# A change to a kernel

A Trainium2 kernel in Tile. Each change is traced through the code before it is run; then its result is given, and at the end why.

## The inputs

From the reference program:

~~~python
D_MODEL = 1024
BATCH = 1
SEQ = 256
DEPTH = 2
DA_HEADS = 4
DA_HEAD_DIM = 64
DA_WIDTH = DA_HEADS * 2 * DA_HEAD_DIM
MLA_HEADS = 4
MLA_Q_RANK = 256
MLA_KV_RANK = 128
MLA_NOPE_DIM = 64
MLA_ROPE_DIM = 32
MLA_V_DIM = 128
ROPE_THETA = 10000.0
AB_IN_WIDTH = 3 * DA_WIDTH + MLA_Q_RANK + MLA_KV_RANK + MLA_ROPE_DIM
AB_MIX_WIDTH = DA_WIDTH + MLA_HEADS * MLA_V_DIM
DIL_HEADS = 16
DIL_HEAD_DIM = 64
DIL_PATTERNS = ((128, 1), (512, 4), (2048, 16))
DIL_Q_BLOCK = 64
Q_BLOCK = 128
MOE_GROUPS = 4
MOE_EXPERTS_PER_GROUP = 8
MOE_EXPERTS = MOE_GROUPS * MOE_EXPERTS_PER_GROUP
MOE_TOP_K = 2
MOE_HIDDEN = 512
MOE_BLOCK = 256
N_EVEN = (DEPTH + 1) // 2
N_ODD = DEPTH // 2
DEEPNORM_ALPHA = (2 * DEPTH) ** 0.25
DEEPNORM_BETA = (8 * DEPTH) ** -0.25
NORM_EPS = 1e-5
kernel_name = 'hybrid_diff_mla_dilated_hmoe_encoder'
_drawn_inputs = setup_inputs
def setup_inputs(seed: int = 0) -> dict:
    key = jax.random.key(seed)
    ks = iter(jax.random.split(key, 32))
    def nrm(shape, scale):
        return jax.random.normal(next(ks), shape, jnp.float32) * scale
    def gain(shape):
        return 1.0 + nrm(shape, 0.02)
    d = D_MODEL
    dil_w = DIL_HEADS * DIL_HEAD_DIM
    return {
        'x': nrm((BATCH, SEQ, d), 1.0),
        'w_in_ab': nrm((N_EVEN, d, AB_IN_WIDTH), d ** -0.5),
        'lam_q1': nrm((N_EVEN, DA_HEAD_DIM), 0.1),
        'lam_k1': nrm((N_EVEN, DA_HEAD_DIM), 0.1),
        'lam_q2': nrm((N_EVEN, DA_HEAD_DIM), 0.1),
        'lam_k2': nrm((N_EVEN, DA_HEAD_DIM), 0.1),
        'diff_norm_g': gain((N_EVEN, 2 * DA_HEAD_DIM)),
        'mla_q_norm_g': gain((N_EVEN, MLA_Q_RANK)),
        'w_uq': nrm((N_EVEN, MLA_Q_RANK, MLA_HEADS * (MLA_NOPE_DIM + MLA_ROPE_DIM)), MLA_Q_RANK ** -0.5),
        'mla_kv_norm_g': gain((N_EVEN, MLA_KV_RANK)),
        'w_ukv': nrm((N_EVEN, MLA_KV_RANK, MLA_HEADS * (MLA_NOPE_DIM + MLA_V_DIM)), MLA_KV_RANK ** -0.5),
        'w_out_ab': nrm((N_EVEN, AB_MIX_WIDTH, d), AB_MIX_WIDTH ** -0.5 * DEEPNORM_BETA),
        'w_in_c': nrm((N_ODD, d, 3 * dil_w), d ** -0.5),
        'w_out_c': nrm((N_ODD, dil_w, d), dil_w ** -0.5 * DEEPNORM_BETA),
        'ln_mix_g': gain((DEPTH, d)),
        'ln_mix_b': nrm((DEPTH, d), 0.02),
        'moe_w_group': nrm((DEPTH, d, MOE_GROUPS), d ** -0.5),
        'moe_b_group': nrm((DEPTH, MOE_GROUPS), 0.01),
        'moe_w_route': nrm((DEPTH, d, MOE_EXPERTS), d ** -0.5),
        'moe_b_route': nrm((DEPTH, MOE_EXPERTS), 0.01),
        'moe_w_gate': nrm((DEPTH, MOE_EXPERTS, d, MOE_HIDDEN), d ** -0.5),
        'moe_w_up': nrm((DEPTH, MOE_EXPERTS, d, MOE_HIDDEN), d ** -0.5),
        'moe_w_down': nrm((DEPTH, MOE_EXPERTS, MOE_HIDDEN, d), MOE_HIDDEN ** -0.5 * DEEPNORM_BETA),
        'ln_ffn_g': gain((DEPTH, d)),
        'ln_ffn_b': nrm((DEPTH, d), 0.02),
    }
def setup_inputs(seed=0):
    import zlib
    import numpy as np
    out = dict(_drawn_inputs(seed))
    spreads = {}
    factors = {'lam_k2': 4.88,
     'diff_norm_g': 24.793,
     'mla_q_norm_g': 8.0,
     'mla_kv_norm_g': 8.0,
     'moe_b_group': 30.519,
     'moe_b_route': 15.868}
    for name, (base, spread) in spreads.items():
        noise = np.random.default_rng([zlib.crc32(name.encode()), seed]).standard_normal(out[name].shape)
        drawn = base * np.exp(spread * noise) if base else spread * noise
        out[name] = __import__('jax').numpy.asarray(drawn.astype(out[name].dtype))
    for name, factor in factors.items():
        out[name] = (out[name] * factor).astype(out[name].dtype)
    return out
~~~

## The kernel

This version passes the check below. Parts that the changes do not touch are left out, as marked.

~~~python
import math
from contextlib import ExitStack
import concourse.bass as bass
import concourse.tile as tile
from concourse import mybir
from concourse._compat import with_exitstack
F32 = mybir.dt.float32
F32R = mybir.dt.float32r
BF16 = mybir.dt.bfloat16
I32 = mybir.dt.int32
AF = mybir.ActivationFunctionType
OP = mybir.AluOpType
AX = mybir.AxisListType
PSUM = bass.MemoryType.PSUM
D = 1024
T = 256
KK = D // 128
HID = 512
GROUPS = 4
PER_GROUP = 8
EXPERTS = GROUPS * PER_GROUP
CAP = 64
SMALL = 32
FIXED = 4
HEAVY = 4
SORTED = EXPERTS - FIXED
BLOCKS = [(2, i) for i in range(0, FIXED + HEAVY, 2)]
BLOCKS += [(4, i) for i in range(FIXED + HEAVY, EXPERTS, 4)]
MAX_EXTRA = (2 * T) // (SMALL + 1)
ALPHA = (2 * 2) ** 0.25
EPS = 1e-5
LAM_INIT = 0.8 - 0.6 * math.exp(-0.3 * 0)
NEG = -1.0e30
RING = 16
PT_BUFS = 3
E_BUFS = 5
WH_BUFS = 3
LOOP_AFTER = len(BLOCKS) - 2
PIECE = 2048
AHEAD = 99
CLOCK = 60
EARLY = 5, 7
WO_ORDER = (0, 4, 1, 5, 2, 6, 3, 7), tuple(range(8))
CLOCK_START = 32
CLOCK_NEXT = 60
CLOCK_LAST = 18
DA_SLOPES = [(2.0 ** (-8.0 / 4)) ** (i + 1) for i in range(4)]
DIL_SLOPES = [(2.0 ** (-8.0 / 16)) ** (i + 1) for i in range(16)]
DA_SCALE = 64.0 ** -0.5
MLA_SCALE = 96.0 ** -0.5
DIL_SCALE = 64.0 ** -0.5
C_ID, C_COS, C_IOTA, C_D32, C_LT8, C_END = 0, 128, 384, 448, 480, 544
@with_exitstack
def trunk(ctx, tc, xT_d, x_d, wab_d, wla_d, wuq_d, wukv_d, woab_d, wc_d, wocd, wr_d, rb_d, gate_d, up_d, down_d,
          pv_d, lnrow_d, lam_d, const_d, tri_d, strip_d, out_d):
    nc = tc.nc
    cst = ctx.enter_context(tc.tile_pool(name="cst", bufs=1))
    ring = ctx.enter_context(tc.tile_pool(name="ring", bufs=RING))
    keep = ctx.enter_context(tc.tile_pool(name="keep", bufs=1))
    small = ctx.enter_context(tc.tile_pool(name="small", bufs=2))
    ps = ctx.enter_context(tc.tile_pool(name="ps", bufs=8, space=PSUM))
    def bank(name):
        return ps.tile([128, 512], F32, tag="bank", name=name)
    def piece(src, name):
        t = ring.tile([128, PIECE], F32, tag="w", name=name)
        nc.sync.dma_start(t, src)
        return t
    def piece_parts(parts, name):
        t = ring.tile([128, PIECE], F32, tag="w", name=name)
        for o, src in parts:
            nc.sync.dma_start(t[:, o:o + src.shape[-1]], src)
        return t
    def copy(i, out, in_):
        if i % 2:
            nc.scalar.activation(out, in_, AF.Copy)
        else:
            nc.vector.tensor_copy(out, in_)
    eps = cst.tile([128, 1], F32, name="eps")
    nc.vector.memset(eps, EPS)
    ones_b = cst.tile([128, 128], BF16, name="ones_b")
    nc.vector.memset(ones_b, 1.0)
    ones_f = cst.tile([128, 128], F32, name="ones_f")
    nc.vector.memset(ones_f, 1.0)
    nc.scalar.preload_act_table_set("natural_log_exp_and_others")
    def keep_clock(b, n):
        for i in range(n):
            nc.tensor.matmul(b[:, 0:128], lhsT=ones_b, rhs=ones_b, start=True, stop=True)
    keep_clock(bank("clk0"), CLOCK_START)
    xT = ring.tile([128, KK, T], F32, tag="w", name="xT0")
    la_w = [ring.tile([128, PIECE], F32, tag="w", name=f"wla{j}") for j in range(2)]
    for a, n in ((0, 1), (1, 1), (2, 2), (4, 2), (6, 2)):
        nc.sync.dma_start(xT[:, a:a + n], xT_d[:, a:a + n])
        o = a % 4 * 448
        nc.sync.dma_start(la_w[a // 4][:, o:o + n * 448], wla_d[:, a * 448:(a + n) * 448])
    pv = cst.tile([128, pv_d.shape[1]], F32, name="pv")
    nc.sync.dma_start(pv, pv_d)
    con = cst.tile([128, C_END], F32, name="con")
    tri = small.tile([128, 128], F32, name="tri_f", bufs=1)
    rb = cst.tile([128, 2, 36], F32, name="rb")
    wr = cst.tile([128, 2, KK, 36], F32, name="wr")
    xn_res = keep.tile([128, 2, D], F32, tag="x", name="x0")
    def load_late():
        nc.sync.dma_start(tri, tri_d)
        nc.sync.dma_start(rb, rb_d.partition_broadcast(128))
        nc.sync.dma_start(wr, wr_d)
        for c in range(2):
            nc.sync.dma_start(xn_res[:, c], x_d[c])
# ... lines 108 to 112 left out
    tri_b = cst.tile([128, 128], BF16, name="tri_b")
    def rstd_of(out, mean_sq, n):
        nc.scalar.activation(out, mean_sq, AF.Ln, bias=eps)
        nc.scalar.activation(out, out, AF.Exp, scale=-0.5)
    marks = {}
    def bias_strip(b, which):
        with ExitStack() as order:
            if "made" in marks:
                order.enter_context(tc.issue_after(marks["made"].ins))
            marks["strip"] = nc.gpsimd.dma_start(b, strip_d[which])
        return b
    def softmax_rows(pool, score, strip, scale, name):
        e = pool.tile([128, 2, T], F32, tag="e", name="e" + name, bufs=E_BUFS)
        st = pool.tile([128, 4], F32, tag="st", name="st" + name, bufs=8)
        if strip is not None:
            t = e
            for c in range(2):
                o = 128 - 128 * c
                nc.vector.tensor_tensor_reduce(t[:, c], score[:, c * T:(c + 1) * T], strip[:, o:o + T], 1.0, 0.0,
                                               OP.add, OP.max, st[:, c:c + 1])
        else:
            t = score.rearrange("p (c k) -> p c k", c=2)
            nc.vector.tensor_reduce(st[:, 0:2], t, axis=AX.X, op=OP.max)
        nc.vector.tensor_scalar(st[:, 0:2], st[:, 0:2], -scale, None, op0=OP.mult)
        for c in range(2):
            marks["exp"] = nc.scalar.activation(e[:, c], t[:, c], AF.Exp, bias=st[:, c:c + 1], scale=scale,
                                                accum_out=st[:, 2 + c:3 + c])
        return e, st
    def transposed(pool, p, name, i):
        pt = bank("pt" + name)
        ptv = pt.rearrange("p (k q) -> p k q", k=2)
        for c in range(2):
            for k in range(2):
                nc.tensor.transpose(ptv[:, k, c * 128:(c + 1) * 128], p[:, c, k * 128:(k + 1) * 128], ident)
        s = pool.tile([128, 2, T], F32, tag="pT", name="pT" + name, bufs=PT_BUFS)
        copy(i, s, ptv)
        return s
    def split_into(parts, src, low=nc.vector):
        high = nc.scalar.activation(parts[0], src, AF.Copy)
        marks["split"] = high, low.tensor_tensor(parts[1], src, parts[0].bitcast(F32), op=OP.subtract)
    def split(pool, src, name):
        parts = [pool.tile([128] + list(src.shape[1:]), F32R, tag=t, name=name + t, bufs=WH_BUFS) for t in ("wh", "wl")]
        split_into(parts, src)
        return parts
    def mm3(out, lhs, rhs, first, last):
        nc.tensor.matmul(out, lhsT=lhs[0], rhs=rhs[0], start=first, stop=False)
        nc.tensor.matmul(out, lhsT=lhs[0], rhs=rhs[1], start=False, stop=False)
        nc.tensor.matmul(out, lhsT=lhs[1], rhs=rhs[0], start=False, stop=last)
    class Jobs:
        def __init__(self):
            self.todo, self.made = [], []
        def put(self, prep, run):
            self.todo.append((prep, run))
        def next(self):
            while len(self.made) < 2 and self.todo:
                prep, run = self.todo.pop(0)
                self.made.append((prep(), run))
            made, run = self.made.pop(0)
            run(made)
    class OutProj:
        def __init__(self, pool, o, w_tiles, order):
            self.pool, self.o, self.w, self.order = pool, o, w_tiles, order
            self.acc, self.done = None, [[0, 0], [0, 0]]
        def prep(self, kk):
            i = self.order.index(kk)
            v = self.w[i // 2][:, i % 2 * 1024:i % 2 * 1024 + 1024]
            return [split(self.pool, v[:, h * 512:(h + 1) * 512], f"wo{kk}{h}") for h in range(2)]
        def prep_piece(self, j):
            parts = [ring.tile([128, PIECE], F32R, tag="w", name=f"wo{j}{n}") for n in "hl"]
            with tc.issue_after(marks["exp"].ins):
                for i in range(4):
                    split_into([p[:, i * 512:(i + 1) * 512] for p in parts], self.w[j][:, i * 512:(i + 1) * 512],
                               nc.gpsimd)
            return {self.order[2 * j + k]: [[p[:, (2 * k + h) * 512:(2 * k + h + 1) * 512] for p in parts] for h in range(2)]
                    for k in range(2)}
        def run(self, kk, w, cs=(0, 1), hs=(0, 1)):
            if self.acc is None:
                self.acc = [[bank(f"mix{c}{h}") for h in range(2)] for c in range(2)]
            for c in cs:
                sl = slice(c * 128, (c + 1) * 128)
                for h in hs:
                    n = self.done[c][h]
                    mm3(self.acc[c][h], [p[:, kk, sl] for p in self.o], w[h], n == 0, n == KK - 1)
                    self.done[c][h] += 1
        def keep_last(self, kks, ws):
            self.last = [(kk, ws[kk]) for kk in kks]
            return self
        def finish(self, c, h):
            for kk, w in self.last:
                self.run(kk, w, (c,), (h,))
            return self.acc[c][h]
    def load_rows(which):
        gb = keep.tile([128, 2, D], F32, tag="gb", name=f"gb{which}")
        for j in range(2):
            nc.gpsimd.dma_start(gb[:, j], lnrow_d[which, j:j + 1, :].partition_broadcast(128))
        return gb
    def moments(stt, c, which):
        mv = small.tile([128, 4], F32, tag="mv", name=f"mv{which}{c}")
        nc.vector.bn_aggr(mv[:, 0:2], stt)
        nc.vector.tensor_scalar(mv[:, 3:4], mv[:, 0:1], -1.0, None, op0=OP.mult)
        rstd_of(mv[:, 2:3], mv[:, 1:2], 1)
        nc.scalar.activation(mv[:, 3:4], mv[:, 3:4], AF.Copy, scale=mv[:, 2:3])
        return mv
    def stats(c, which):
        return small.tile([128, 2, 6], F32, tag="bn", name=f"bn{which}{c}")
    def carried(r, name):
        accs = {}
        for h in range(2):
            for c in range(2):
                accs[c, h] = bank(f"fin{name}{c}{h}")
                nc.tensor.matmul(accs[c, h], lhsT=ident, rhs=r[:, c, h * 512:(h + 1) * 512], start=True, stop=False)
        return accs
    def moments_of(accs, which):
        stt = [stats(c, which) for c in range(2)]
        mv = small.tile([128, 4, 2], F32, tag="mv2", name=f"mv2{which}")
        for h in range(2):
            for c in range(2):
                nc.vector.bn_stats(stt[c][:, h], accs[c, h])
        for c in range(2):
            nc.vector.bn_aggr(mv[:, 0:2, c], stt[c])
        rstd_of(mv[:, 2], mv[:, 1], 1)
        nc.vector.scalar_tensor_tensor(mv[:, 3], mv[:, 0], -1.0, mv[:, 2], op0=OP.mult, op1=OP.mult)
        return [[mv[:, i, c:c + 1] for i in range(4)] for c in range(2)]
    def centred(out, acc, mv):
        nc.scalar.activation(out, acc, AF.Identity, bias=mv[3], scale=mv[2])
    def scaled(out, r, mv):
        for h in range(2):
            sl = slice(h * 512, (h + 1) * 512)
            nc.vector.tensor_scalar(out[:, sl], r[:, sl], mv[:, 0:1], mv[:, 2:3], op0=OP.subtract, op1=OP.mult)
    def gcol(which, kk):
        g0 = 8 + 16 * which + kk
        return pv[:, g0:g0 + 1], pv[:, g0 + 8:g0 + 9]
    def affine_col(i, out, src, which, kk):
        g, bb = gcol(which, kk)
        if i % 2:
            nc.scalar.activation(out, src, AF.Identity, bias=bb, scale=g)
        else:
            nc.vector.tensor_scalar(out, src, g, bb, op0=OP.mult, op1=OP.add)
    def columns(out, r, c, k4, which):
        b = bank(f"tr{which}{c}{k4}")
        for k in range(4):
            kk = 4 * k4 + k
            nc.tensor.transpose(b[:, k * 128:(k + 1) * 128], r[:, c, kk * 128:(kk + 1) * 128], ident)
        nc.scalar.activation(out, b.rearrange("p (k t) -> p k t", k=4), AF.Copy)
    def affine_rows(x, gb):
        made = [nc.gpsimd.tensor_tensor(x[:, c], x[:, c], gb[:, j], op=op)
                for c in range(2) for j, op in enumerate((OP.mult, OP.add))]
        return made[0], made[2]
    def behind(later, earlier):
        tc.add_manual_dep(later.ins, earlier.ins.name,
                          mybir.DependencyInfo(mybir.DependencyClass.Sync, mybir.DependencyReason.DATA), reason="behind")
    wrb = cst.tile([128, KK, 36], F32, name="wrb")
    wsum = cst.tile([128, 72], F32, name="wsum")
    def prepare_router(layer, after):
        g0 = 8 + 32 * layer
        g, bb = [pv[:, o:o + KK][:, :, None].to_broadcast([128, KK, 36]) for o in (g0, g0 + 8)]
        with tc.issue_after(marks["strip"].ins):
            nc.gpsimd.tensor_tensor(wrb, wr[:, layer], bb, op=OP.mult)
            nc.gpsimd.tensor_tensor(wr[:, layer], wr[:, layer], g, op=OP.mult)
        with tc.issue_after(after.ins):
            if layer == 0:
                nc.vector.tensor_copy(tri_b, tri)
# ... lines 275 to 280 left out
    def mixer_norm(pool, op, x_in, r, layer):
        which = 2 * layer
        clk = bank(f"clk{layer}")
        keep_clock(clk, 1)
        lg_ps = []
        rT = [pool.tile([128, KK, 128], F32, tag=f"y{c}", name=f"rT{layer}{c}", bufs=1) for c in range(2)]
        stt = [stats(c, which) for c in range(2)]
        mvs = []
        def residual(c, h):
            sl = slice(h * 512, (h + 1) * 512)
            nc.vector.scalar_tensor_tensor(r[:, c, sl], x_in[:, c, sl], ALPHA, op.finish(c, h),
                                           op0=OP.mult, op1=OP.add)
            marks["res"] = nc.vector.bn_stats(stt[c][:, h], r[:, c, sl])
        def turned(c, k4):
            columns(rT[c][:, 4 * k4:4 * k4 + 4], r, c, k4, which)
        def logits(c, k4):
            if k4 == 0:
                lg_ps.append(bank(f"lg{layer}{c}"))
            for kk in range(4 * k4, 4 * k4 + 4):
                last = nc.tensor.matmul(lg_ps[c][:, 0:36], lhsT=rT[c][:, kk], rhs=wr[:, layer, kk],
                                        start=kk == 0, stop=kk == KK - 1)
            return last
        residual(0, 0)
        residual(0, 1)
        mvs.append(moments(stt[0], 0, which))
        turned(0, 0)
        turned(0, 1)
# ... lines 308 to 312 left out
        logits(0, 1)
        mvs.append(moments(stt[1], 1, which))
        logits(1, 0)
        return lg_ps, mvs, logits(1, 1), clk
    def halves(r, mvs, xh, xl):
        for c in range(2):
            if c == 0:
                scaled(r[:, c], r[:, c], mvs[c])
            for h in range(2):
                sl = slice(h * 512, (h + 1) * 512)
                if c:
                    with tc.issue_after(high.ins):
                        centred(r[:, c, sl], r[:, c, sl], [mvs[c][:, i:i + 1] for i in range(4)])
                high = nc.scalar.activation(xh[:, c, sl], r[:, c, sl], AF.Copy)
                low = nc.gpsimd.tensor_tensor(xl[:, c, sl], r[:, c, sl], xh[:, c, sl].bitcast(F32), op=OP.subtract)
        return low
    def route(pool, lg_ps, mvs, layer):
        v = nc.vector
        def t(shape, name, dt=F32):
            return pool.tile([128] + shape, dt, tag="rt_" + name, name=f"{name}{layer}", bufs=1)
        lg, gsel, f8, r8 = t([2, 36], "lg"), t([2, 4], "gsel"), t([2, 8], "f8"), t([2, 8], "r8")
        key, cmax, gd = t([2, 32], "key"), t([2], "cmax"), t([2], "gd")
        M = t([2, 32], "M", BF16)
        rk = [bank(f"rk{layer}{c}") for c in range(2)]
        def groups(a):
            return a.rearrange("p (g e) -> p g e", g=4)
        def spread(a):
            return a[:, None, :].to_broadcast([128, 4, 8])
        def chosen(c):
            return gsel[:, c, :, None].to_broadcast([128, 4, 8])
        for c in range(2):
            mv = mvs[c]
            with tc.issue_after(marks["f8" if c else "res"].ins):
                v.scalar_tensor_tensor(lg[:, c], wsum[:, 36:72], mv[:, 0:1], lg_ps[c][:, 0:36],
                                       op0=OP.mult, op1=OP.add)
# ... lines 348 to 354 left out
            v.tensor_tensor(fs, groups(lg[:, c, 4:36]), chosen(c), op=OP.mult)
            marks["f8"] = v.tensor_reduce(f8[:, c], fs.rearrange("p g e -> p e g"), axis=AX.X, op=OP.add)
            sh = [128, 8, 8]
            x = t([8, 2, 8], "x8")
# ... lines 359 to 396 left out
        def ordered(W):
# ... lines 398 to 401 left out
            big = pool.tile([128, n, n], F32, tag="y0", name=f"big{layer}", bufs=1)
# ... lines 403 to 405 left out
            one = pool.tile([128, n, n], F32, tag="y1", name=f"one{layer}", bufs=1)
# ... lines 407 to 429 left out
            n_i = t([1], "n_i", I32)
            marks["ordered"] = v.tensor_copy(n_i, n_f)
            return ids, out, extra, lite, n_i
        return key, weights_of, ordered
    def select(pool, keys, ne, cap, name, step=2):
        sel = pool.tile([128, 2, ne, cap], F32R, tag="sel", name="sel" + name)
        for c in range(0, 2, step):
            sh = [128, step, ne, cap]
            marks["sel"] = nc.vector.tensor_tensor(sel[:, c:c + step], iota[:, None, None, 0:cap].to_broadcast(sh),
                                    keys[:, c:c + step, :, None].to_broadcast(sh), op=OP.is_equal)
        return sel.rearrange("p c e s -> p c (e s)")
    def slot_side(pool, sel, ws, ne, cap, name):
        n = ne * cap
        b = bank("slot" + name)
        for c in range(2):
            nc.tensor.matmul(b[0:n, 0:ne], lhsT=sel[:, c].bitcast(F32), rhs=ws[:, c], start=c == 0, stop=c == 1)
        for c in range(2):
            nc.tensor.transpose(b[0:n, 128 * (c + 1):128 * (c + 2)], sel[:, c].bitcast(F32), ident)
        wcol = pool.tile([128, 1], F32, tag="wcol", name="wcol" + name)
        for s in range(ne):
            nc.vector.tensor_copy(wcol[cap * s:cap * s + cap], b[cap * s:cap * s + cap, s:s + 1])
        selT = pool.tile([128, 256], F32R, tag="selT", name="selT" + name)
        nc.scalar.activation(selT[0:n], b[0:n, 128:384], AF.Copy)
        return wcol, selT, b
    def gather(xg, parts, which, sel, n, name, k2s=range(KK // 2)):
        for k2 in k2s:
            b = bank("xg" + name)
            for k in range(2):
                kk = 2 * k2 + k
                for c in range(2):
                    for j in range(2):
                        nc.tensor.matmul(b[:, k * n:(k + 1) * n], lhsT=parts[j][:, c, kk * 128:(kk + 1) * 128],
                                         rhs=sel[:, c], start=c + j == 0, stop=c + j == 2)
            for k in range(2):
                kk = 2 * k2 + k
                affine_col(k2 % 2, xg[:, kk], b[:, k * n:(k + 1) * n], which, kk)
    def hidden(pool, g_ps, u_ps, n, name):
        h = pool.tile([128, HID], F32, tag="h", name="h" + name, bufs=1)
        marks["silu"] = nc.scalar.activation(h[0:n], g_ps[0:n], AF.Silu)
        nc.vector.tensor_tensor(h[0:n], h[0:n], u_ps[0:n], op=OP.mult)
        hT = pool.tile([128, 4, 128], F32, tag="hT", name="hT" + name)
        b = bank("hT" + name)
        bv = b.rearrange("p (k s) -> p k s", k=4)
        for k in range(4):
            turn = nc.tensor.transpose(bv[:, k, 0:n], h[0:n, k * 128:(k + 1) * 128], ident[0:n, 0:n])
        nc.vector.tensor_copy(hT[:, :, 0:n], bv[:, :, 0:n])
        return hT, turn
    def combine(pool, y_ps, side, n, r, name, first=False, accs=None):
        wcol, selT, _ = side
        yh = pool.tile([128, 2, 512], F32R, tag="y0", name="yh" + name, bufs=1)
        yl = pool.tile([128, 2, 512], F32R, tag="y1", name="yl" + name, bufs=1)
        for h in range(2):
            last = nc.scalar.activation(yh[0:n, h], y_ps[h][0:n], AF.Copy, scale=wcol[0:n])
            nc.vector.scalar_tensor_tensor(yl[0:n, h], y_ps[h][0:n], wcol[0:n], yh[0:n, h].bitcast(F32),
                                           op0=OP.mult, op1=OP.subtract)
# ... lines 485 to 499 left out
    moe_w = [{}, {}]
    def load_block(ws, layer, p, upto=99, ids=None):
        w = ws.setdefault(p, {})
        ne, first = BLOCKS[p]
        which = ws.setdefault(("at", p), {})
        for i in range(len(w), min(upto, 6 * ne)):
# ... lines 506 to 515 left out
            else:
                w[j, e, o] = piece(src, name)
    def expert_block(pool, layer, p, ws, xg, side, r, fetch):
        name = f"_{layer}_{p}"
        ne = BLOCKS[p][0]
# ... lines 521 to 547 left out
    def extra_block(pool, layer, parts, key, W, extra, lite, r):
        name = f"_x{layer}"
        v = nc.vector
        oh = pool.tile([128, 32], F32, tag="x_oh", name="x_oh")
        v.tensor_scalar(oh, extra, 0.0, None, op0=OP.is_gt)
        v.tensor_tensor(oh, oh, desc32, op=OP.mult)
        dm = pool.tile([128, 2], F32, tag="x_dm", name="x_dm")
        v.tensor_reduce(dm[:, 0:1], oh, axis=AX.X, op=OP.max)
        v.tensor_scalar(oh, oh, dm[:, 0:1], None, op0=OP.is_equal)
        eid = pool.tile([128, 1], I32, tag="x_eid", name="x_eid")
        v.tensor_scalar(eid, dm[:, 0:1], -1.0, float(EXPERTS), op0=OP.mult, op1=OP.add)
        ohb = oh[:, None, :].to_broadcast([128, 2, 32])
        pr = pool.tile([128, 2, 2, 32], F32, tag="x_pr", name="x_pr")
        v.tensor_tensor(pr[:, 0], key, ohb, op=OP.mult)
        v.tensor_tensor(pr[:, 1], W, ohb, op=OP.mult)
        col = pool.tile([128, 2, 2, 1], F32, tag="x_col", name="x_col")
        v.tensor_reduce(col, pr, axis=AX.X, op=OP.add)
        rem = pool.tile([128, 32], F32, tag="x_rem", name="x_rem")
# ... lines 566 to 575 left out
        xg = pool.tile([128, KK, CAP], F32, tag="x_xg", name="x_xg", bufs=1)
        gather(xg, parts, 2 * layer, sel, CAP, name)
        def piece(src, q):
            w = pool.tile([128, 1024], F32, tag=f"y{q % 2}", name="x_w", bufs=1)
            nc.gpsimd.dma_start(w, src[layer, bass.ds(e, 1), :, q * 1024:(q + 1) * 1024].rearrange("o p n -> (o p) n"))
            return w
# ... lines 582 to 597 left out
    def moe(layer, acc, x_in, xn, after):
        with tc.tile_pool(name=f"moe{layer}", bufs=2) as pool:
            xh = pool.tile([128, 2, D], F32R, name=f"xh{layer}", bufs=1)
            xl = keep.tile([128, 2, D], F32R, tag="xT", name=f"xl{layer}")
            if xn is None:
                xn = keep.tile([128, 2, D], F32, tag="r", name=f"r{layer}")
            lg_ps, mvs, last_lg, clk = mixer_norm(pool, acc, x_in, xn, layer)
            parts = (xh, xl)
            key, weights_of, ordered = route(pool, lg_ps, mvs, layer)
            low = halves(xn, mvs, xh, xl)
            gb = load_rows(2 * layer)
            r = xn
            ws = moe_w[layer]
            load_block(ws, layer, 0)
            W = ids = None
            for q in range(len(BLOCKS) // 2):
                name = f"_{layer}_q{q}"
                ne, first = BLOCKS[2 * q]
                cap = 128 // ne
                if first < FIXED:
                    keys = key[:, :, first:first + 2 * ne]
                else:
                    keys = keyS[:, :, first - FIXED:first - FIXED + 2 * ne]
                sel = select(pool, keys, 2 * ne, cap, name, 1 if q == 0 else 2)
                xg = keep.tile([128, KK, 4 * CAP], F32, tag=("x", "gb")[q % 2], name="xg" + name)
                def fetch(k2s):
                    gather(xg, parts, 2 * layer, sel, 4 * CAP, name, k2s)
                fetch(range(2 if q == 0 else 4))
                if q == 0:
                    with tc.issue_after(marks["sel"].ins):
                        W = weights_of()
                        ids, (keyS, WS), extra, lite, n_i = ordered(W)
                    with tc.issue_after(low.ins):
                        for first in affine_rows(r, gb):
                            behind(first, marks["ordered"])
                for p in (2 * q, 2 * q + 1):
                    if p + 1 < len(BLOCKS):
                        load_block(ws, layer, p + 1, AHEAD if p == LOOP_AFTER else 99, ids)
                    o = 128 * (p % 2)
                    at = BLOCKS[p][1]
                    def side():
                        w = W[:, :, at:at + ne] if at < FIXED else WS[:, :, at - FIXED:at - FIXED + ne]
                        return slot_side(pool, sel[:, :, o:o + 128], w, ne, cap, f"_{layer}_{p}")
                    last, accs = expert_block(pool, layer, p, ws.pop(p), xg, side, r, fetch)
                    if p == LOOP_AFTER:
                        n = nc.values_load(n_i[0:1, 0:1], min_val=0, max_val=MAX_EXTRA)
                        with tc.If(n > 0):
                            with tc.For_i(0, n):
                                extra_block(pool, layer, parts, key, W, extra, lite, r)
                        load_block(ws, layer, p + 1, 99, ids)
                if q == 0:
                    with tc.issue_after(last_lg.ins):
                        keep_clock(clk, CLOCK)
            nxt = after()
            with tc.issue_after(marks["silu"].ins):
                nc.scalar.preload_act_table_set("natural_log_exp_and_others")
        return nxt, r, accs
    def out_columns(name):
        t = [ring.tile([128, PIECE], F32R, tag="w", name=f"{name}{j}").rearrange("p (k t) -> p k t", k=KK)
             for j in range(2)]
        def put(kk, src):
            nc.scalar.activation(t[0][:, kk], src, AF.Copy)
            return nc.vector.tensor_tensor(t[1][:, kk], src, t[0][:, kk].bitcast(F32), op=OP.subtract)
        return t, put
    def qk_job(pool, jobs, x, w, keep_, key, j, scale, name, made=None):
        v = made or w.rearrange("p (k n) -> p k n", k=KK)[:, :, 128 * j:128 * j + 128]
        def prep():
            if made:
                return [[p[:, 8 * j + 4 * i:8 * j + 4 * i + 4] for p in made] for i in range(2)]
            return [split(pool, v[:, 4 * i:4 * i + 4], f"{name}h{i}") for i in range(2)]
        def run(ws):
            if j == 0:
                keep_[key] = pool.tile([128, 2, T], F32, tag="qk", name=name, bufs=2)
            b = bank(name)
            for kk in range(KK):
                mm3(b[:, 0:T], [p[:, kk % 4] for p in ws[kk // 4]], [p[:, kk] for p in x], kk == 0, kk == KK - 1)
            if j:
                with tc.issue_after(marks["hold"][-1].ins):
                    nc.vector.tensor_copy(keep_[key][:, 1], b[:, 0:T])
            else:
                nc.scalar.activation(keep_[key][:, 0], b[:, 0:T], AF.Copy, scale=scale)
        jobs.put(prep, run)
    def v_job(pool, jobs, x, w, i, out, banks, name):
        v = w.rearrange("p (k n) -> p k n", k=4)
        def prep():
            with ExitStack() as order:
                for m in marks.get("hold", ()) if i < 2 else ():
                    order.enter_context(tc.issue_after(m.ins))
                return [split(pool, v[:, k], f"{name}h{i}{k}") for k in range(2 * (i % 2), 2 * (i % 2) + 2)]
        def run(ws):
            if i == 0:
                banks.extend(bank(f"{name}{c}") for c in range(2))
            for c in range(2):
                for k in range(2):
                    kk = 2 * i + k
                    mm3(banks[c], [p[:, kk, c * 128:(c + 1) * 128] for p in x], ws[k], kk == 0, kk == KK - 1)
            if i == 3:
                for c in range(2):
                    copy(c, out[:, c], banks[c])
        jobs.put(prep, run)
    def heads_ab(pool, xT):
        lam = cst.tile([128, 2], F32, name="lam")
        lamv = pool.tile([128, 256], F32, tag="e", name="lamv", bufs=E_BUFS)
        nlam = cst.tile([128, 1], F32, name="nlam")
        dg = pool.tile([128, 1], F32, name="dg")
        nc.vector.tensor_scalar(dg, pv[:, 0:1], 1.0 - LAM_INIT, None, op0=OP.mult)
        o_parts, put_out = out_columns("oT")
        vab = keep.tile([128, 2, 2, 512], F32, tag="gb", name="vab")
        qkm = keep.tile([128, 2, 4, T], F32, tag="r", name="qkm")
        xh = ring.tile([128, KK, T], F32R, tag="w", name="xh0")
        xl = keep.tile([128, KK, T], F32R, tag="xT", name="xl0")
        x = (xh, xl)
        cqkv = [bank(f"cqkv{j}") for j in range(4)]
        for k2 in range(4):
            if k2:
                ks = slice(2 * k2, 2 * k2 + 2)
                split_into((xh[:, ks], xl[:, ks]), xT[:, ks])
            w = la_w[k2 // 2][:, k2 % 2 * 896:k2 % 2 * 896 + 896].rearrange("p (k n) -> p k n", k=2)
            for k in range(2):
                kk = 2 * k2 + k
                with ExitStack() as order:
                    if k2 == 0:
                        split_into((xh[:, kk], xl[:, kk]), xT[:, kk])
                        for m in marks["split"]:
                            order.enter_context(tc.issue_after(m.ins))
                    lp = split(pool, w[:, k], f"wlah{kk}")
                xr = [p[:, kk] for p in x]
# ... lines 725 to 731 left out
        mla = ring.tile([128, PIECE], F32, tag="w", name="mla")
# ... lines 733 to 735 left out
        def qk_jobs(h):
            w = qk_w[0] if h == 0 else piece(wab_d[h], f"wqk{h}")
            for j in range(2):
                qk_job(pool, jobs, x, w, qks, h, j, DA_SCALE, f"qk{h}{j}")
# ... lines 740 to 745 left out
        load_late()
        wo = [piece(woab_d[j], f"wo{j}") for j in range(4)]
        def diff_scores(h):
            qk = qks[h]
# ... lines 750 to 755 left out
            o = 1280 + 384 * (h % 2)
            strip = bias_strip(mla[:, o:o + 384], h)
            e1, st1 = softmax_rows(pool, sc[0], strip, 1.0, f"a{h}")
            e2, st2 = softmax_rows(pool, sc[1], strip, 1.0, f"b{h}")
            nc.vector.reciprocal(st1[:, 2:4], st1[:, 2:4])
            nc.vector.reciprocal(st2[:, 2:4], st2[:, 2:4])
# ... lines 762 to 767 left out
        def apply(pT, va, h, name):
            b = bank(name)
            for k in range(2):
                nc.tensor.matmul(b[:, 0:T], lhsT=va[:, k, h * 128:(h + 1) * 128], rhs=pT[:, k],
                                 start=k == 0, stop=k == 1)
            return b
        pts, pvs, rss = {}, {}, {}
        def diff_pv(va, h):
            pvs[h] = apply(pts[h], va, h, f"o{h}")
            sq = pool.tile([128, T], F32, tag="sq", name=f"osq{h}", bufs=2)
            nc.scalar.activation(sq, pvs[h][:, 0:T], AF.Square, scale=128.0 ** -0.5)
            rss[h] = sq
        def diff_norm(h):
            b = bank(f"oms{h}")
            nc.tensor.matmul(b[:, 0:T], lhsT=ones_f, rhs=rss[h], start=True, stop=True)
            rs = pool.tile([128, T], F32, tag="rs", name=f"ors{h}", bufs=2)
            rstd_of(rs, b[:, 0:T], T)
            nc.vector.scalar_tensor_tensor(rs, pvs[h][:, 0:T], dg, rs, op0=OP.mult, op1=OP.mult)
            return put_out(h, rs)
# ... lines 787 to 789 left out
        QM, KM = qkm[:, 0], qkm[:, 1]
        def rope(out, b, name):
            tm = ropes
            nc.vector.tensor_tensor(tm[64:96, 0], b[64:96, 0:T], cosin[64:96], op=OP.mult)
            nc.vector.tensor_tensor(tm[64:96, 1], b[96:128, 0:T], cosin[96:128], op=OP.mult)
            nc.vector.tensor_tensor(out, tm[64:96, 0], tm[64:96, 1], op=OP.add)
        def rms_cols(srcs, out, gains, name):
            b = bank(name)
            for j, s in enumerate(srcs):
                sq = pool.tile([128, T], F32, tag="sq", name=f"{name}sq{j}", bufs=2)
                nc.scalar.activation(sq, s[:, 0:T], AF.Square, scale=(128.0 * len(srcs)) ** -0.5)
                nc.tensor.matmul(b[:, 0:T], lhsT=ones_f, rhs=sq, start=j == 0, stop=j == len(srcs) - 1)
            rs = pool.tile([128, T], F32, tag="rs", name=name + "rs", bufs=2)
            rstd_of(rs, b[:, 0:T], T)
            for j, s in enumerate(srcs):
                last = nc.vector.scalar_tensor_tensor(out[j], s[:, 0:T], pv[:, gains + j:gains + j + 1], rs,
                                                      op0=OP.mult, op1=OP.mult)
            marks["rms"] = last,
        jobs.next()
        rms_cols(cq, [cqT[:, 0], cqT[:, 1]], 1, "cqms")
        rms_cols([ckv], [ckvT], 3, "ckvms")
        marks["hold"] = marks["rms"]
        rope(KM[64:96, 0], kr, "kr_t")
        for h in range(1, 4):
            nc.gpsimd.tensor_copy(KM[64:96, h], KM[64:96, 0])
        jobs.next()
        lq = lw[:, 0:1024].rearrange("p (k h n) -> p k h n", k=2, h=4)
# ... lines 817 to 830 left out
        def mla_scores(h):
            b = bank(f"scm{h}")
            for c in range(2):
                nc.tensor.matmul(b[:, c * T:(c + 1) * T], lhsT=QM[0:96, h, c * 128:(c + 1) * 128], rhs=KM[0:96, h],
                                 start=True, stop=True)
            e, st = softmax_rows(pool, b, None, MLA_SCALE, f"m{h}")
            nc.vector.reciprocal(st[:, 2:4], st[:, 2:4])
            for c in range(2):
                nc.vector.tensor_scalar(e[:, c], e[:, c], st[:, 2 + c:3 + c], None, op0=OP.mult)
            return e
        def mla_pv(h):
            b = apply(pts["m", h], vb, h, f"om{h}")
            return put_out(4 + h, b[:, 0:T])
# ... lines 844 to 849 left out
        def t_diff(h):
            pts[h] = transposed(pool, ed[h], f"d{h}", h)
        def t_mla(h):
            pts["m", h] = transposed(pool, em[h], f"m{h}", h)
        op = OutProj(pool, o_parts, wo, WO_ORDER[0])
        def out_job(kk):
            jobs.put(lambda: op.prep(kk), lambda w: op.run(kk, w))
# ... lines 857 to 888 left out
        em[2] = mla_scores(2)
        ed[3] = diff_scores(3)
        jobs.next()
        diff_pv(va, 2)
        em[3] = mla_scores(3)
        jobs.next()
        prepare_router(0, diff_norm(2))
        t_diff(3)
        t_mla(2)
        jobs.next()
        load_block(moe_w[0], 0, 0, EARLY[0])
        ws = op.prep_piece(3)
        diff_pv(va, 3)
        mla_pv(2)
        t_mla(3)
        jobs.next()
        diff_norm(3)
        jobs.next()
        mla_pv(3)
        jobs.next()
        return op.keep_last([7, 3], ws)
    def heads_c(pool, x, ws, res, gb):
        qk_w, v_w, wo, made = ws
        o_parts, put_out = out_columns("oTc")
        va = keep.tile([128, 2, D], F32, tag="gb", name="vc")
        jobs, qks = Jobs(), {}
        vbanks = [[], []]
        def qk_jobs(p):
            for j in range(2):
                qk_job(pool, jobs, x, qk_w[p], qks, p, j, DIL_SCALE, f"qkc{p}{j}",
                       None if p else made)
        def v_jobs(h):
            for i in range(4):
                v_job(pool, jobs, x, v_w[2 * h + i // 2], i, va[:, :, h * 512:(h + 1) * 512], vbanks[h], f"vc{h}")
        qk_jobs(0)
        v_jobs(0)
        for p in range(1, 4):
            qk_jobs(p)
        v_jobs(1)
        for p in range(4, 8):
            qk_jobs(p)
        op = OutProj(pool, o_parts, wo, WO_ORDER[1])
        def out_job(kk):
            jobs.put(lambda: op.prep(kk), lambda w: op.run(kk, w))
        for kk in range(6):
            out_job(kk)
        def scores(p):
            qk = qks[p]
            sc = [bank(f"scc{p}{s}") for s in range(2)]
            for c in range(2):
                for s in range(2):
                    nc.tensor.matmul(sc[s][:, c * T:(c + 1) * T],
                                     lhsT=qk[64 * s:64 * s + 64, 0, c * 128:(c + 1) * 128],
                                     rhs=qk[64 * s:64 * s + 64, 1], start=True, stop=True)
            es = []
            for s in range(2):
                hd = 2 * p + s
                strip = pool.tile([128, 384], F32, tag="strip", name=f"stripc{hd}", bufs=2)
                bias_strip(strip, 4 + hd)
                e, st = softmax_rows(pool, sc[s], strip, 1.0, f"c{hd}")
                nc.vector.reciprocal(st[:, 2:4], st[:, 2:4])
                for c in range(2):
                    nc.vector.tensor_scalar(e[:, c], e[:, c], st[:, 2 + c:3 + c], None, op0=OP.mult)
                es.append(e)
            return es
        pts = {}
        def transposes(p):
            pts[p] = [transposed(pool, es[p][s], f"c{p}{s}", s) for s in range(2)]
        def attend(p):
            b = bank(f"oc{p}")
            for k in range(2):
                for s in range(2):
                    nc.tensor.matmul(b[64 * s:64 * s + 64, 0:T], lhsT=va[:, k, 128 * p + 64 * s:128 * p + 64 * s + 64],
                                     rhs=pts[p][s][:, k], start=k == 0, stop=k == 1)
            return put_out(p, b[:, 0:T])
        es = {}
        for i in range(4):
            jobs.next()
        es[0] = scores(0)
        with tc.issue_after(marks["strip"].ins):
            for first in affine_rows(res, gb):
                behind(first, marks["hold"][1])
        jobs.next()
        jobs.next()
        for p in range(1, 8):
            jobs.next()
            if p > 1:
                transposes(p - 2)
            jobs.next()
            if p > 1:
                mark = attend(p - 2)
            es[p] = scores(p)
            if p == 3:
                for i in range(4):
                    jobs.next()
                prepare_router(1, mark)
        transposes(6)
        jobs.next()
        jobs.next()
        attend(6)
        load_block(moe_w[1], 1, 0, EARLY[1])
        ws = op.prep_piece(3)
        transposes(7)
        jobs.next()
        jobs.next()
        attend(7)
        jobs.next()
        jobs.next()
        return op.keep_last([6, 7], ws)
    with tc.tile_pool(name="mix0", bufs=1) as pool:
        acc = heads_ab(pool, xT)
    def load_c():
        qk, v = {}, []
        qk[0] = piece(wc_d[0], "wqkc0")
        made = [ring.tile([128, 2 * KK, 128], F32R, tag="w", name=f"wqkc0{n}") for n in "hl"]
        w = qk[0].rearrange("p (k n) -> p k n", k=KK)
        for j in range(2):
            for i in range(2):
                src = w[:, 4 * i:4 * i + 4, 128 * j:128 * j + 128]
                split_into([p[:, 8 * j + 4 * i:8 * j + 4 * i + 4] for p in made], src, nc.gpsimd)
        marks["made"] = marks["split"][1]
        v += [piece(wc_d[8 + i], f"wvc{i}") for i in range(2)]
        for p in range(1, 4):
# ... lines 1012 to 1015 left out
        return qk, v, [piece(wocd[j], f"woc{j}") for j in range(4)], made
    ws, x, accs = moe(0, acc, xn_res, None, load_c)
    with tc.tile_pool(name="mix1", bufs=1) as pool:
        xl = keep.tile([128, KK, T], F32R, tag="xT", name="xl1")
        xh = keep.tile([128, KK, T], F32R, tag="x", name="xh1")
        with tc.issue_after(marks["fin"].ins):
            keep_clock(bank("clkn"), CLOCK_NEXT)
        mvs = moments_of(accs, 1)
        for h in range(2):
            sl = slice(h * 512, (h + 1) * 512)
            nc.vector.tensor_scalar(x[:, 0, sl], accs[0, h], mvs[0][0], mvs[0][2], op0=OP.subtract, op1=OP.mult)
            centred(x[:, 1, sl], accs[1, h], mvs[1])
            for k2 in (2 * h, 2 * h + 1):
                b = bank(f"tr1{k2}")
                t = pool.tile([128, 2, T], F32, tag="e", name=f"xt1{k2}", bufs=E_BUFS)
                ks = slice(2 * k2, 2 * k2 + 2)
                for k in range(2):
                    kk = 2 * k2 + k
                    for c in range(2):
                        nc.tensor.transpose(b[:, k * T + c * 128:k * T + (c + 1) * 128],
                                            x[:, c, kk * 128:(kk + 1) * 128], ident)
                for k in range(2):
                    affine_col(k2, t[:, k], b[:, k * T:(k + 1) * T], 1, 2 * k2 + k)
                split_into((xh[:, ks], xl[:, ks]), t)
        marks["hold"] = marks["split"]
        acc = heads_c(pool, (xh, xl), ws, x, load_rows(1))
    _, r, accs = moe(1, acc, x, x, lambda: None)
    gb = load_rows(3)
    mvs = moments_of(accs, 3)
    for h in range(2):
        sl = slice(h * 512, (h + 1) * 512)
        for c in range(2):
            o, mv = r[:, c, sl], mvs[c]
            if (c, h) == (1, 0):
                centred(o, accs[c, h], mv)
                for j, op in enumerate((OP.mult, OP.add)):
                    nc.gpsimd.tensor_tensor(o, o, gb[:, j, sl], op=op)
            else:
                nc.vector.scalar_tensor_tensor(o, accs[c, h], mv[0], gb[:, 0, sl], op0=OP.subtract, op1=OP.mult)
                nc.vector.scalar_tensor_tensor(o, o, mv[2], gb[:, 1, sl], op0=OP.mult, op1=OP.add)
            (nc.sync, nc.scalar)[c].dma_start(out_d[c, :, sl], o)
def _shape_constants(np):
    con = np.zeros((128, C_END), np.float32)
    con[:, C_ID:C_ID + 128] = np.eye(128, dtype=np.float32)
    d = np.arange(384)[None, :] - 128 - np.arange(128)[:, None]
    n = np.zeros(d.shape, np.int64)
    for window, step in ((128, 1), (512, 4), (2048, 16)):
# ... lines 1063 to 1077 left out
def _layout(np, i):
    f = {k: np.asarray(v) for k, v in i.items()}
    def rows(w, parts):
        k = w.shape[0] // 128
        w = w.reshape(k, 128, w.shape[1])
        return np.concatenate([w[:, :, a:b] for a, b in parts], 2).transpose(1, 0, 2).reshape(128, -1)
    x = f["x"][0]
    xT = x.T.reshape(KK, 128, T).transpose(1, 0, 2)
    w = f["w_in_ab"][0]
    qk = [rows(w, [(s * 512 + 128 * h, s * 512 + 128 * h + 128) for s in (0, 1)]) for h in range(4)]
# ... lines 1088 to 1095 left out
    wukv = rows(f["w_ukv"][0], [(192 * h, 192 * h + 64) for h in range(4)]
                + [(192 * h + 64, 192 * h + 192) for h in range(4)])
    def pieces(w, order):
        return w.reshape(8, 128, D)[list(order)].reshape(4, 2, 128, D).transpose(0, 2, 1, 3).reshape(4, 128, 2048)
    w = f["w_in_c"][0]
    wc = [rows(w, [(s * 1024 + 128 * p, s * 1024 + 128 * p + 128) for s in (0, 1)]) for p in range(8)]
# ... lines 1102 to 1118 left out
    con, tri, strips = _shape_constants(np)
    named = dict(xT=xT, x=x.reshape(2, 128, D), wab=wab, wla=la, wuq=wuq, wukv=wukv, woab=pieces(f["w_out_ab"][0], WO_ORDER[0]),
                 wc=np.stack(wc), woc=pieces(f["w_out_c"][0], WO_ORDER[1]), wr=wr, rb=rb, gate=g, up=u, down=dn, pv=pv,
                 lnrow=lnrow, lam=lam, con=con, tri=tri, strips=strips)
    return {k: np.ascontiguousarray(v) for k, v in named.items()}
def kernel(**inputs):
# ... lines 1125 to 1130 left out
    for k, a in named.items():
        arrays[f"in_{k}_dram"] = a
        args.append(nc.dram_tensor(f"in_{k}_dram", a.shape, mybir.dt.from_np(a.dtype), kind="ExternalInput").ap())
    args.append(nc.dram_tensor("out_0_dram", (2, 128, D), F32, kind="ExternalOutput").ap())
    with tile.TileContext(nc) as tc:
        trunk(tc, *args)
    r = run_bass_kernel_spmd(nc, [arrays], core_ids=[0])
    return r.results[0]["out_0_dram"].reshape(1, T, D)
~~~

## The check

Each version is built for the chip and then run in the instruction-level simulator with its race detector on. The run must end, and the outputs must be finite and agree with the reference within bounds. A version can fail by a data race, a semaphore race, a deadlock, NaN or inf, wrong values, a read of memory that it has not written, or a refusal by the build. The simulator fills memory that was never written with NaN and refuses most reads of bytes that still belong to an earlier tile. Tile gives a tile its slot at its first write; tiles of one tag take their slots in the order in which the code first writes them, while other ready work may be reordered; a deadlock over slots is found when the kernel is built.

## Change 1, to the kernel above

~~~diff
--- before.py
+++ after.py
@@ -170,7 +170,8 @@
             made, run = self.made.pop(0)
             run(made)
     class OutProj:
-        def __init__(self, pool, o, w_tiles, order):
+        def __init__(self, pool, o, w_tiles, order, low=nc.gpsimd):
+            self.low = low
             self.pool, self.o, self.w, self.order = pool, o, w_tiles, order
             self.acc, self.done = None, [[0, 0], [0, 0]]
         def prep(self, kk):
@@ -182,7 +183,7 @@
             with tc.issue_after(marks["exp"].ins):
                 for i in range(4):
                     split_into([p[:, i * 512:(i + 1) * 512] for p in parts], self.w[j][:, i * 512:(i + 1) * 512],
-                               nc.gpsimd)
+                               self.low)
             return {self.order[2 * j + k]: [[p[:, (2 * k + h) * 512:(2 * k + h + 1) * 512] for p in parts] for h in range(2)]
                     for k in range(2)}
         def run(self, kk, w, cs=(0, 1), hs=(0, 1)):
@@ -201,8 +202,8 @@
             for kk, w in self.last:
                 self.run(kk, w, (c,), (h,))
             return self.acc[c][h]
-    def load_rows(which):
-        gb = keep.tile([128, 2, D], F32, tag="gb", name=f"gb{which}")
+    def load_rows(which, tag="gb"):
+        gb = keep.tile([128, 2, D], F32, tag=tag, name=f"gb{which}")
         for j in range(2):
             nc.gpsimd.dma_start(gb[:, j], lnrow_d[which, j:j + 1, :].partition_broadcast(128))
         return gb
@@ -907,7 +908,7 @@
         mla_pv(3)
         jobs.next()
         return op.keep_last([7, 3], ws)
-    def heads_c(pool, x, ws, res, gb):
+    def heads_c(pool, x, ws, res):
         qk_w, v_w, wo, made = ws
         o_parts, put_out = out_columns("oTc")
         va = keep.tile([128, 2, D], F32, tag="gb", name="vc")
@@ -927,7 +928,7 @@
         v_jobs(1)
         for p in range(4, 8):
             qk_jobs(p)
-        op = OutProj(pool, o_parts, wo, WO_ORDER[1])
+        op = OutProj(pool, o_parts, wo, WO_ORDER[1], nc.vector)
         def out_job(kk):
             jobs.put(lambda: op.prep(kk), lambda w: op.run(kk, w))
         for kk in range(6):
@@ -948,7 +949,7 @@
                 e, st = softmax_rows(pool, sc[s], strip, 1.0, f"c{hd}")
                 nc.vector.reciprocal(st[:, 2:4], st[:, 2:4])
                 for c in range(2):
-                    nc.vector.tensor_scalar(e[:, c], e[:, c], st[:, 2 + c:3 + c], None, op0=OP.mult)
+                    marks["scale"] = nc.vector.tensor_scalar(e[:, c], e[:, c], st[:, 2 + c:3 + c], None, op0=OP.mult)
                 es.append(e)
             return es
         pts = {}
@@ -965,9 +966,6 @@
         for i in range(4):
             jobs.next()
         es[0] = scores(0)
-        with tc.issue_after(marks["strip"].ins):
-            for first in affine_rows(res, gb):
-                behind(first, marks["hold"][1])
         jobs.next()
         jobs.next()
         for p in range(1, 8):
@@ -978,6 +976,10 @@
             if p > 1:
                 mark = attend(p - 2)
             es[p] = scores(p)
+            if p == 7:
+                with tc.issue_after(marks["strip"].ins):
+                    for first in affine_rows(res, load_rows(1, "xT")):
+                        behind(first, marks["scale"])
             if p == 3:
                 for i in range(4):
                     jobs.next()
@@ -1038,7 +1040,7 @@
                     affine_col(k2, t[:, k], b[:, k * T:(k + 1) * T], 1, 2 * k2 + k)
                 split_into((xh[:, ks], xl[:, ks]), t)
         marks["hold"] = marks["split"]
-        acc = heads_c(pool, (xh, xl), ws, x, load_rows(1))
+        acc = heads_c(pool, (xh, xl), ws, x)
     _, r, accs = moe(1, acc, x, x, lambda: None)
     gb = load_rows(3)
     mvs = moments_of(accs, 3)
~~~

### Trace

**1. The diff, hunk by hunk.**
- `OutProj.__init__` gains `low=nc.gpsimd` and stores `self.low`.
- `prep_piece` passes `self.low` to `split_into`. The buffers are two ring tiles of tag "w" and `self.w[j]`.
- `load_rows` gains `tag="gb"`. The tile is `[128, 2, D]` F32 in `keep`, which has one buffer per tag.
- `heads_c` loses its parameter `gb`, and its caller no longer evaluates `load_rows(1)`.
- `heads_c` builds its `OutProj` with `nc.vector`.
- `scores` records `marks["scale"]`.
- The `affine_rows(res, gb)` block after `scores(0)` goes. A new one at `p == 7` runs `affine_rows(res, load_rows(1, "xT"))`, with `behind` on `marks["scale"]`.

**2. Names.** Is `nc` visible in the default `low=nc.gpsimd`? The class body runs inside `trunk`, after `nc = tc.nc`, and a class body reads variables of the enclosing function. Layer 0 builds `OutProj(pool, o_parts, wo, WO_ORDER[0])`, so it keeps `nc.gpsimd`. Both uses of `gb` in `heads_c` are gone: the parameter, and the loop that read it. The call `heads_c(pool, (xh, xl), ws, x)` matches four parameters, with `res` the tile `x`. `marks["scale"]` is set in each `scores` call, first at p = 0, so it exists at p = 7.

**3. The low half on VectorE.** The instruction is `low.tensor_tensor(parts[1], src, parts[0].bitcast(F32), op=OP.subtract)`. All operands are SBUF, [128, 512], 4-byte, and start at partition 0. The Trainium skill's Vector engine page warns of a hang when two SBUF inputs start in different quadrants; here both start in quadrant 0, so the instruction is not of that kind. The output dtype F32R from VectorE is what `split` already produces through its default `low=nc.vector`, and the arithmetic is the same fp32 subtraction. The read of `parts[0]` follows the ACT write of the same tile, a cross-engine dependency that Tile tracks. The enclosing `issue_after(marks["exp"].ins)` only constrains ACT instructions, so it adds nothing to the vector instruction. That closes legality.

**4. Could the vector version block on a ring slot?** `parts[1]` is first written by the low instruction, now on VectorE. Live ring tiles at that point: `oTc` 2 and `woc` at most 4, then 7 tiles from `load_block(moe_w[1], 1, 0, EARLY[1])`, since `min(7, 12)` is 7 if each index makes one tile (part of `load_block` is left out). With the two parts the total is at most 15, and RING is 16. The qk pieces of p = 1 to 7, the v pieces and `made` have their last readers in jobs 1 to 24, and `wqkc0` has its last in `load_c`, all traced before. The order of first writes in tag "w" is not changed by the engine swap. VectorE work that frees a slot, such as the splits of the earlier out jobs, does not depend on this low half.

**5. Readers of `marks["split"]`.** `prep_piece` now leaves a VectorE instruction in `marks["split"][1]` instead of a GpSimd one. `marks["hold"] = marks["split"]` was taken before `heads_c`, and `marks["made"]` is set in `load_c`, which ran in layer 0's `after()`. Layer 1 passes `lambda: None`. No printed line reads the new value.

**6. Is tag "xT" free at p = 7?** Its holder is `xl1`, the low half of `x`, read by every `qk_job` and `v_job` run. If any such job were traced after the new tile's first write, that write would wait for the job, and the build would deadlock if the job waited in turn on that write or on work behind it. The job list:
- qk(0): jobs 1-2.
- v(0): 3-6.
- qk(1..3): 7-12.
- v(1): 13-16.
- qk(4..7): 17-24.
- out jobs: 25-30.

The calls: four before `scores(0)`, giving 4; two more, giving 6. Trip p = 1 takes 7 and 8. p = 2 takes 9 and 10. p = 3 takes 11 and 12, then the inner four take 13-16. p = 4 takes 17-18, p = 5 takes 19-20, p = 6 takes 21-22, and p = 7 takes 23-24, both before `scores(7)` and the new block. Job 24 is qk(7), j = 1, the last reader of `x`. `Jobs.next` may already have prepared job 25, but `op.prep` reads only `self.w`, not `x`. So all accessors of `xl1` are traced before `load_rows(1, "xT")`, and its DMAs wait for their release.

**7. Size and the next holder.** `xl1` is KK × T × 4 = 8 × 256 × 4 = 8192 bytes per partition, and the new tile is 2 × 1024 × 4 = 8192. No growth. The next tile of the tag is `xl` in `moe(1)`, first written by `halves`, after the affine instructions that read the gains in program order. Those do not need anything from `moe(1)`, so no cycle arises there. Tag "gb" now runs from layer 0's last `xg` to `vc`, then `load_rows(2)`: one holder fewer.

**8. GpSimd order and the manual edges.** The argument `load_rows(1, "xT")` is evaluated inside `issue_after(marks["strip"].ins)`, so the two row DMAs and four affine instructions sit behind strip 15 on GpSimd. Does strip 15 wait on something behind them? It needs a "strip" slot (two buffers), freed when head 13's VectorE reduction finishes; that precedes. `behind(first, marks["scale"])` makes the first affine instruction of each row block wait for head 15's last scaling on VectorE. That scaling needs strip 15, issued earlier, and the exp. No later strip exists. The chain is strip, softmax, scale, affine, with no edge back. The row DMAs wait for PE's reads in qk(7), which need splits on ACT and VectorE but nothing on GpSimd behind them.

**9. The DMA into the gains.** The Trainium skill's DMA page says data has landed only when the full completion increment has arrived. `gb` is a Tile tile, so the affine read is tracked against both `gb[:, 0]` and `gb[:, 1]` writes. Each GpSimd multiply feeds an add over the same partitions, with Tile's dependency recorded as well.

**10. Value of `res` over the longer wait.** Does anything in the interval expect the affine value? `heads_c` used `res` only in the moved block. The transposes of `x` into `xh`/`xl` precede `heads_c` and want the unscaled rows, because `affine_col` applies the gains. The next reader is `residual` in `mixer_norm`, with `x_in` = `x`; it is traced after `heads_c` returns, so it depends on the affine writes. Between, `prepare_router(1, mark)` (partly left out) in its printed lines touches `wr`, `wrb` and `pv`, not `x`. Each row half gets multiply then add exactly once.

**11. Weighing.** The riskiest access is the row-gain DMA into the slot of `xl1`. It closes on the count in step 6: `jobs.next()` has taken job 24 before `if p == 7:`. The vector low half is legal and its slot demand fits. No fault was found; the forecast is that the version passes.

Verdict before the run: it passes the check (chance of passing: 93 in 100).

### Result

The version passed the check.

## Why change 1 passed

A near version deadlocked:

~~~text
DeadlockException: Deadlock detected!
Tile vc_3987 (needed by I-4162, InstActivation from kernel.py::75) is waiting for a slot of tag 'gb' of pool 'keep' (bufs=1); all of that tag's slots are held by gb1_3982.
Tile stripc6_4478 (needed by I-4479, InstDMACopy from kernel.py::122) is waiting for a slot of tag 'strip' of pool 'mix1' (bufs=2); all of that tag's slots are held by stripc4_4358, stripc5_4370.
Tile qkc31h1wh_4386 (needed by I-4388, InstActivation from kernel.py::151) is waiting for a slot of tag 'wh' of pool 'mix1' (bufs=3); all of that tag's slots are held by qkc30h0wh_4311, qkc30h1wh_4315, qkc31h0wh_4382.
[cut]
~~~

From that version to this one:

~~~diff
--- before.py
+++ after.py
@@ -203,6 +203,6 @@
                 self.run(kk, w, (c,), (h,))
             return self.acc[c][h]
-    def load_rows(which):
-        gb = keep.tile([128, 2, D], F32, tag="gb", name=f"gb{which}")
+    def load_rows(which, tag="gb"):
+        gb = keep.tile([128, 2, D], F32, tag=tag, name=f"gb{which}")
         for j in range(2):
             nc.gpsimd.dma_start(gb[:, j], lnrow_d[which, j:j + 1, :].partition_broadcast(128))
@@ -909,5 +909,5 @@
         jobs.next()
         return op.keep_last([7, 3], ws)
-    def heads_c(pool, x, ws, res, gb):
+    def heads_c(pool, x, ws, res):
         qk_w, v_w, wo, made = ws
         o_parts, put_out = out_columns("oTc")
@@ -979,5 +979,5 @@
             if p == 7:
                 with tc.issue_after(marks["strip"].ins):
-                    for first in affine_rows(res, gb):
+                    for first in affine_rows(res, load_rows(1, "xT")):
                         behind(first, marks["scale"])
             if p == 3:
@@ -1041,5 +1041,5 @@
                 split_into((xh[:, ks], xl[:, ks]), t)
         marks["hold"] = marks["split"]
-        acc = heads_c(pool, (xh, xl), ws, x, load_rows(1))
+        acc = heads_c(pool, (xh, xl), ws, x)
     _, r, accs = moe(1, acc, x, x, lambda: None)
     gb = load_rows(3)
~~~

The change moves the affine rows from just after `scores(0)` to `p == 7`, so the row gains must be in a single-buffer slot of `keep` at that point. The line that keeps this right is `affine_rows(res, load_rows(1, "xT"))`. By then `jobs.next()` has run job 24, the last reader of `xl1`. The next holder of "xT", `xl`, comes only in `moe(1)`. Tag "gb" stays free for `va`.

The near version called `load_rows(1)` at the `heads_c` call, so `gb1` took the "gb" slot before `va`. Its release needed `affine_rows(res, gb)` at `p == 7`, which waits for head 15's last scaling through `behind(first, marks["scale"])`. The message agrees: `vc_3987` waits for tag 'gb', held by `gb1_3982`.

The way back is likely as follows, from the code. `attend(0)`, called at p = 2, reads `va`, so its first matmul, which is the first write of bank `oc0`, cannot run. Tiles of one tag are first written in code order, so the later tiles of tag "bank", those of `scores(2)` among them, stay behind it, and head 15 is never scaled. The other two waits fit this: heads 4 and 5 get no scores, so `stripc4` and `stripc5` stay held, and job 11, qk(3) with j = 0, never runs, so its "wh" tiles stay held.

The deciding rule, that a tile waits while its tag's slots are all held, comes from the message. The chain back to `vc` comes from the code. The low half on VectorE passed here too; behaviour on a chip is not run.

The trace in hindsight. The forecast was right. Step 6 decided it: recounted, calls 1 to 6 come before trip p = 1, trips 1 to 3 and the inner four reach 16, and trips 4 to 7 reach 24, where qk(7) ends.

Step 7 is false in "Tag "gb" now runs from layer 0's last `xg` to `vc`". `BLOCKS` has 4 + 6 = 10 entries, so q runs 0 to 4, and the last `xg` (q = 4) has tag "x". The last one in "gb" is q = 3. The finding stands. Step 7 also counts "one holder fewer" without following what that holder would have blocked.

Step 4's sum, 2 + 4 + 7 + 2 = 15 of 16, rests on the left-out part of `load_block`. The pass settles that doubt and step 8's absence of a cycle.

To carry over. When the use of a tile in a single-buffer tag is moved later, list every tile of that tag first written in between. Check whether the moved use waits, through slots of other tags, on one of them, and count the last reader of the slot's previous holder.
